# A change to a kernel

A Trainium2 kernel in raw Bass. Each change is traced through the code before it is run; then its result is given, and at the end why.

## The inputs

From the reference program:

~~~python
D_MODEL = 1024
BATCH = 1
SEQ = 512
DEPTH = 2
GRID_W = 64
CTX_LEN = 256
N_EVEN = (DEPTH + 1) // 2
N_ODD = DEPTH // 2
HEAD_DIM = 64
BLK = 128
POOL_WINDOWS = (2, 4, 8, 16)
POOL_GROUPS = 4
POOL_CH = D_MODEL // 2
POOL_GC = POOL_CH // POOL_GROUPS
B_HEADS = (D_MODEL // 2) // HEAD_DIM
B_KV = B_HEADS // 4
WINDOW = 128
AB_IN = POOL_CH + (B_HEADS + 2 * B_KV) * HEAD_DIM
C_HEADS = D_MODEL // HEAD_DIM
C_KV = C_HEADS // 4
C_IN = (C_HEADS + 2 * C_KV) * HEAD_DIM
D_FF = (8 * D_MODEL // 3) // 128 * 128
ROPE_BASE = 10000.0
EPS = 1e-6
NEG = -1e30
kernel_name = "hybrid_pool_window_global_convffn_dit"
_drawn_inputs = setup_inputs
def setup_inputs(seed: int = 0) -> dict:
    key = jax.random.key(seed)
    ks = jax.random.split(key, 24)
    f32 = jnp.float32
    D = D_MODEL
    def nrm(k, shape, s):
        return jax.random.normal(k, shape, f32) * s
    return {
        "x": nrm(ks[0], (BATCH, SEQ, D), 1.0),
        "c": nrm(ks[1], (BATCH, D), 1.0),
        "ctx": nrm(ks[2], (BATCH, CTX_LEN, D), 1.0),
        "c_ctx": nrm(ks[3], (D,), 1.0),
        "ada_w": nrm(ks[4], (DEPTH, D, 6 * D), 0.5 * D ** -0.5),
        "ada_b": nrm(ks[5], (DEPTH, 6 * D), 0.02),
        "mix_pre_g": 1.0 + nrm(ks[6], (DEPTH, D), 0.02),
        "mix_post_g": 1.0 + nrm(ks[7], (DEPTH, D), 0.02),
        "ffn_pre_g": 1.0 + nrm(ks[8], (DEPTH, D), 0.02),
        "ffn_post_g": 1.0 + nrm(ks[9], (DEPTH, D), 0.02),
        "ab_w_in": nrm(ks[10], (N_EVEN, D, AB_IN), D ** -0.5),
        "ab_w_out": nrm(ks[11], (N_EVEN, POOL_CH + B_HEADS * HEAD_DIM, D), D ** -0.5),
        "pool_w": nrm(ks[12], (N_EVEN, POOL_GROUPS, POOL_GC, POOL_GC), POOL_GC ** -0.5),
        "pool_scale": 1.0 + nrm(ks[13], (N_EVEN, POOL_CH), 0.1),
        "sink_logit": nrm(ks[14], (N_EVEN, B_KV, B_HEADS // B_KV), 0.5),
        "c_w_qkv": nrm(ks[15], (N_ODD, D, C_IN), D ** -0.5),
        "c_w_out": nrm(ks[16], (N_ODD, C_HEADS * HEAD_DIM, D), D ** -0.5),
        "c_q_g": 1.0 + nrm(ks[17], (N_ODD, HEAD_DIM), 0.02),
        "c_k_g": 1.0 + nrm(ks[18], (N_ODD, HEAD_DIM), 0.02),
        "ffn_w_up": nrm(ks[19], (DEPTH, D, 2 * D_FF), D ** -0.5),
        "ffn_conv_w": nrm(ks[20], (DEPTH, 3, 2 * D_FF), 3 ** -0.5),
        "ffn_conv_b": nrm(ks[21], (DEPTH, 2 * D_FF), 0.02),
        "ffn_w_down": nrm(ks[22], (DEPTH, D_FF, D), D_FF ** -0.5),
    }
def setup_inputs(seed=0):
    import zlib
    import numpy as np
    out = dict(_drawn_inputs(seed))
    spreads = {}
    factors = {'mix_pre_g': 7.853,
     'mix_post_g': 6.608,
     'ffn_pre_g': 5.258,
     'ffn_post_g': 7.096,
     'sink_logit': 8.0,
     'c_q_g': 8.0,
     'c_k_g': 8.0,
     'ffn_conv_b': 5.403}
    for name, (base, spread) in spreads.items():
        noise = np.random.default_rng([zlib.crc32(name.encode()), seed]).standard_normal(out[name].shape)
        drawn = base * np.exp(spread * noise) if base else spread * noise
        out[name] = __import__('jax').numpy.asarray(drawn.astype(out[name].dtype))
    for name, factor in factors.items():
        out[name] = (out[name] * factor).astype(out[name].dtype)
    return out
~~~

## The kernel

This version passes the check below. Parts that the changes do not touch are left out, as marked.

~~~python
from contextlib import ExitStack
import concourse.bass as bass
from concourse import mybir
F32 = mybir.dt.float32
F32R = mybir.dt.float32r
BF16 = mybir.dt.bfloat16
ALU = mybir.AluOpType
ACT = mybir.ActivationFunctionType
AX_X = mybir.AxisListType.X
P = 128
BANK = 512
D = 1024
KC = D // P
# ... lines 14 to 16 left out
TOK = SEQ + CTX
HD = 64
# ... lines 19 to 22 left out
UBUF = SEQ + CTX + 4 * PAD
# ... lines 24 to 32 left out
UNITS = {"proj0": 12, "out0": 8, "up0": 2 * FT, "down0": 2 * FT,
# ... lines 34 to 46 left out
PROJ = {
# ... lines 48 to 62 left out
def fill_ada():
    at = {}
# ... lines 65 to 67 left out
    at[slot] = [("P", 0, 0)]
# ... lines 69 to 72 left out
def fill_steps(l):
    if l == 0:
        at, slot = fill_ada()
# ... lines 76 to 84 left out
    at = {3 * u + 1: [("H", u, 0)] for u in range(4)}
# ... lines 86 to 93 left out
def attention_steps(groups, order, fill):
    steps, turned = [], []
# ... lines 96 to 102 left out
    for g in range(len(groups) + 1):
        n = len(groups[g - 1][2]) if g else 0
        at = {c * slots // n: c for c in range(n)}
# ... lines 106 to 132 left out
def hybrid_backbone_kernel(nc, x_in, c, ctx_in, c_ctx, ada_w, ada_b, mix_pre_g, mix_post_g, ffn_pre_g,
# ... lines 134 to 137 left out
    with es:
        cursor = [(nc.sbuf_base + 63) // 64 * 64]
        def sb(name, shape, dt=F32, at=None):
            size = 2 if dt == BF16 else 4
            for s in shape[1:]:
                size *= s
            size = (size + 63) // 64 * 64
            if at is None:
                at = cursor[0]
                cursor[0] += size
            t = nc.alloc_sbuf_tensor_at(name, shape, dt, offset=at)
            return t, at + size
# ... lines 150 to 153 left out
        hT_hi = keep("hT_hi", [P, KC, TOK], F32R)
        hT_lo = keep("hT_lo", [P, KC, TOK], F32R)
        raw = keep("raw", [P, RAW, 1024])
        split_at = cursor[0]
        w_hi = keep("w_hi", [P, 4, 1024], F32R)
        w_lo = keep("w_lo", [P, 4, 1024], F32R)
        ident = keep("ident", [P, P])
# ... lines 161 to 192 left out
        def ada_memory(tag, acc_at, slots_at, bias_at, post_at):
            acc = sb(f"ada_acc_{tag}", [P, 2, D], F32, acc_at)[0]
            slots = [sb(f"ada_w_{tag}{i}", [P, D], F32, o)[0] for i, o in enumerate(slots_at)]
# ... lines 196 to 199 left out
        start_w = [sb(f"start_w{i}", [P, 2, D], F32, o)[0]
                   for i, o in enumerate([region + 4 * 1024, region + 12 * 1024] + [xn_at + 6 * KB4 + i * 2 * KB4 for i in range(3)])]
# ... lines 202 to 209 left out
        v1, a = sb("v1", [P, ALL_T, C_KV, 2, HD], F32R, a)
        qkn_at = a
        qkn, a = sb("qkn", [P, BANK], F32, a)
        qka, a = sb("qka", [P, BANK], F32, a)
        qkb, a = sb("qkb", [P, BANK], F32, a)
        qks, a = sb("qks", [P, 1024], F32R, a)
        sq, a = sb("sq", [P, BANK], F32, a)
        qk_ss, a = sb("qk_ss", [P, 8], F32, a)
        qk_ms, a = sb("qk_ms", [P, 8], F32, a)
# ... lines 219 to 224 stand in the diff
        q0T, a = sb("q0T", [P, B_HEADS, TOK], F32R, region)
        k0T, a = sb("k0T", [P, 2, B_KV, TOK], F32R, a)
        v0, a = sb("v0", [P, ALL_T, B_KV, 2, HD], F32R, a)
        d0, a = sb("d0", [P, 2, UBUF], F32R, a)
        d1, _ = sb("d1", [P, 2, UBUF], F32R, a)
        d_hi, d_lo = ([d[:, i, :] for d in (d0, d1)] for i in range(2))
        sums, a = sb("sums", [P, 2, UBUF], F32, a)
        ubuf, a = sb("ubuf", [P, 4, UBUF], F32, a)
        assert a <= region + 4 * (C_HEADS * SEQ + 2 * C_KV * TOK + 2 * ALL_T * C_KV * HD)
# ... lines 234 to 246 left out
        ada0_at = region + 4 * (B_HEADS * TOK + 2 * B_KV * TOK + 2 * ALL_T * B_KV * HD)
# ... lines 248 to 275 left out
        ps = es.enter_context(nc.psum_tensor("ps", [P, 8, BANK], F32))
        psf = ps[:, :, :].rearrange("p b n -> p (b n)")
        def bank(n, width=BANK):
            return psf[:, n * BANK:n * BANK + width]
# ... lines 280 to 289 left out
        used = {k: sem(f"{k}_w_used") for k in UNITS if not k.startswith("out")}
        closed = {k: sem(f"{k}_closed") for k in ("pe", "act", "dve", "pool")}
        sems = {}
        def s(name):
            if name not in sems:
                sems[name] = sem(name)
            return sems[name]
# ... lines 297 to 302 left out
        def close(eng, name):
            eng.drain().then_inc(closed[name], 1)
# ... lines 305 to 309 left out
        def load_unit(sp, phase, m, src, width, turn=0, per_turn=0):
            n = FIRST_UNIT[phase] + m
            if n >= RAW:
                sp.wait_ge(lo_split, turn * per_turn + (n - RAW + 1))
            sp.dma_start(raw_view(n % RAW, src, width), src).then_inc(landed[n % RAW], 16)
# ... lines 315 to 319 left out
        def out_w(l, part, u, k0=0, k1=2):
# ... lines 321 to 328 left out
        def out_split_hi(act, l, u):
# ... lines 330 to 333 left out
            nc.scalar.activation(out_w(l, 0, u), four(raw[:, n % RAW, :]), ACT.Copy).then_inc(hi_split, 1)
# ... lines 335 to 339 left out
        def out_half0(pe, l, t, k, acc):
            tt = slice(t * P, (t + 1) * P)
# ... lines 342 to 345 left out
        def split_hi(act, phase, m, width, turn=0, per_turn=0, free=True):
            n = FIRST_UNIT[phase] + m
            act.wait_ge(landed[n % RAW], turn * (16 * per_turn // RAW) + 16 * (n // RAW + 1))
            if free:
                ring = RINGS[phase[:-1]]
                act.wait_ge(used[phase], turn * per_turn + (m - ring + 1))
            nc.scalar.activation(w_hi[:, unit_slot(phase, m), 0:width], raw[:, n % RAW, 0:width],
                                 ACT.Copy).then_inc(hi_split, 1)
        def split_lo(pool, phase, m, width, turn=0, per_turn=0, by=nc.gpsimd):
            n = FIRST_UNIT[phase] + m
            pool.wait_ge(hi_split, turn * per_turn + (n + 1))
            slot = unit_slot(phase, m)
            by.tensor_tensor(w_lo[:, slot, 0:width], raw[:, n % RAW, 0:width],
                                    w_hi[:, slot, 0:width].bitcast(F32), ALU.subtract).then_inc(lo_split, 1)
        def wait_split(pe, phase, m, turn=0, per_turn=0):
            pe.wait_ge(lo_split, turn * per_turn + (FIRST_UNIT[phase] + m + 1))
        def mm3(outp, s_hi, s_lo, m_hi, m_lo, first, last):
            nc.tensor.matmul(outp, s_hi, m_hi, start=first, stop=False, skip_group_check=True)
            nc.tensor.matmul(outp, s_hi, m_lo, start=False, stop=False, skip_group_check=True)
            return nc.tensor.matmul(outp, s_lo, m_hi, start=False, stop=last, skip_group_check=True)
        def setup_sync(sp):
            def ld(dst, src):
                sp.dma_start(dst, src).then_inc(rows_landed, 16)
            def ld_conv(dst, src):
                sp.dma_start(dst, src).then_inc(s("conv_landed"), 16)
# ... lines 371 to 383 left out
        def late_sync(sp):
            def ld(dst, src):
                sp.dma_start(dst, src).then_inc(late_landed, 16)
# ... lines 387 to 394 left out
        def setup_tensor(pe):
            pe.wait_ge(rows_landed, 16 * 6)
            for n, (t, r) in enumerate(((0, VEC_ROWS), (1, CONV_ROWS), (2, CONV_ROWS), (3, BIAS_ROWS))):
                if n == 1:
                    pe.wait_ge(s("conv_landed"), 16 * 4)
                nc.tensor.transpose(bank(n, r), vecs[0:r, t, :], ident[0:r, 0:r]).then_inc(s("rows_turned"), 1)
            close(pe, "pe")
        SETUP_DVE = 5
        def setup_vector(dve):
# ... lines 404 to 416 left out
            nc.vector.tensor_tensor(cstat[:, :, C_AT:C_AT + 2].rearrange("p k v -> p v k"),
                                    cols[:, 32:48].rearrange("p (v k) -> p v k", v=2),
                                    silu[:, 0, :].rearrange("p (v k) -> p v k", v=2), ALU.mult).then_inc(s("setup_dve"), 1)
# ... lines 420 to 435 left out
        def ada_load(sp, n, mem, l, rows, cols_, turn=0):
            sp.wait_ge(s("ada_mac"), turn * (2 * KC) + (START_MACS + 2 * (n - ADA_RING + 1)))
# ... lines 438 to 448 left out
        def ada_mac(dve, mem, n, k, turn=0):
            acc, slots = mem[0], mem[1]
            if k == 0:
                dve.wait_ge(s("ada_sum"), turn + (2 + n // KC))
            else:
                dve.wait_ge(s("ada_mac"), turn * (2 * KC) + (START_MACS + 2 * n))
            dve.wait_ge(s(f"ada_landed{n % ADA_RING}"), turn * (16 * KC // ADA_RING) + 16 * (n // ADA_RING + 3))
# ... lines 456 to 475 left out
        def ada_columns(dve, n, l, blocks, b):
            dve.wait_ge(s("ada_turned"), n)
            turned = bank(b, 2 * BANK).rearrange("p (k r) -> p r k", r=P)
            for i in blocks:
                sub, what = divmod(i, 3)
                for v in range(2):
                    src = turned[:, ada_row(l, i, v), :]
# ... lines 483 to 562 left out
        def x_rms(pool, tag, t):
            pool.wait_ge(s("norm_sq"), norm_base(tag, "sq") + t + 1)
# ... lines 565 to 569 left out
        def x_normed(dve, tag, t):
            dve.wait_ge(s("norm_rms"), norm_base(tag, "rms") + 2 * t + 2)
            nc.vector.tensor_scalar(xn[:, t, :], x[:, t, :], xrms[:, t:t + 1], None, ALU.mult).then_inc(s("norm_xn"), 1)
# ... lines 573 to 592 left out
        def late_vector(dve):
# ... lines 594 to 597 left out
            nc.vector.tensor_copy(ident_b[:, :], ident[:, :]).then_inc(s("late_dve"), 1)
            nc.vector.tensor_copy(mask_b[:, :, :], mask_f[:, :, :]).then_inc(s("late_dve"), 1)
            nc.vector.tensor_scalar(nsink[:, :], nsink[:, :], -1.0, None, ALU.mult).then_inc(s("late_dve"), 1)
# ... lines 601 to 604 left out
        def norm_vector(dve, tag, before, nt):
# ... lines 606 to 610 left out
            for k in range(KC):
                dve.wait_ge(s("norm_h32"), norm_base(tag, "h32") + ns * (k + 1))
                nc.vector.tensor_copy(hT_hi[:, k, 0:T], h32[:, k % 2, 0:T]).then_inc(s("norm_split"), 1)
                dve.wait_ge(s("norm_split"), norm_base(tag, "split") + 2 * k + 1)
                nc.vector.tensor_tensor(hT_lo[:, k, 0:T], h32[:, k % 2, 0:T], hT_hi[:, k, 0:T].bitcast(F32),
                                        ALU.subtract).then_inc(s("norm_split"), 1)
            close(dve, "dve")
        def norm_tensor(pe, tag, before, nt, b0, fill):
            after_phase(pe, before)
            ns = 2 if nt == ALL_T else 1
            for k in range(KC):
                if k >= 2:
                    pe.wait_ge(s("norm_h32"), norm_base(tag, "h32") + ns * (k - 1))
                for t in range(nt):
                    if k == 0 and t == 0:
                        pe.wait_ge(s("norm_xn"), norm_base(tag, "xn") + nt)
                    mm = nc.tensor.transpose(bank(b0 + 2 * (k % 2), 1024)[:, t * P:(t + 1) * P],
                                             xn[:, t, k * P:(k + 1) * P], ident[:, :])
# ... lines 629 to 635 left out
        def token_tiles(l):
            out = []
            for gi, (kind, _, w, nt, h0) in enumerate(PROJ[l]):
                if kind != "pool":
                    heads = w // HD if kind == "q" else w // HD // 2
                    out += [(gi, kind, t, heads, h0) for t in range(nt)]
            return out
        def rope_plan(l):
            base, n, tb, m = [], 0, [], 0
            for _, kind, _, heads, _ in token_tiles(l):
# ... lines 646 to 652 stand in the diff
            m = 0
            for _, c0, width, _, _ in PROJ[l]:
                for u in range(4):
                    src = w[2 * u * P:(2 * u + 2) * P, c0:c0 + width].rearrange("(k p) n -> p k n", p=P)
                    load_unit(sp, f"proj{l}", m, src, 2 * width)
# ... lines 658 to 667 stand in the diff
                pe.wait_ge(s("norm_split"), norm_base(tag, "split") + 2 * (k + 1))
                if k % 2 == 0:
                    wait_split(pe, phase, k // 2)
                slot, c0 = unit_slot(phase, k // 2), (k % 2) * width
                if kind == "pool":
                    for t0_, w in STREAMS:
# ... lines 674 to 680 stand in the diff
            return chunk
        def proj_tensor(pe, l):
            phase = f"proj{l}"
            base, tb = rope_plan(l)
            tiles = token_tiles(l)
            q_t = (q0T[:, :, :], qT[:, :].rearrange("p (h n) -> p h n", h=C_HEADS))[l]
            def turn(n):
# ... lines 688 to 694 stand in the diff
                    if nb >= 2:
# ... lines 696 to 702 stand in the diff
                def wv(part, k, c0, w):
                    slot = unit_slot(phase, m + k // 2)
                    return part[:, slot, (k % 2) * width + c0:(k % 2) * width + c0 + w]
                if kind == "pool":
                    for f in range(1, 4):
                        if f == 3:
                            pe.wait_ge(s("u_read"), 2)
                        for k in range(KC):
                            for c0, w in STREAMS:
                                mm = mm3(bank(U_BANK[f], 1024)[:, c0:c0 + w], wv(w_hi, k, f * P, P), wv(w_lo, k, f * P, P),
                                         hT_hi[:, k, c0:c0 + w], hT_lo[:, k, c0:c0 + w], k == 0, k == KC - 1)
                            if f == 3 and k in (1, 3, 5):
                                mm.then_inc(used[phase], 1)
                        mm.then_inc(s("u_done"), 1)
# ... lines 717 to 740 stand in the diff
                for f in windows:
                    pe.wait_ge(s("pool_d"), 2 * f + 2)
                    if f >= 2:
                        pe.wait_ge(s("pool_out"), 4 * (f - 1))
                    for v, (c0, w) in enumerate(STREAMS):
                        p0 = PADDED[v][0]
                        mm = mm3(bank(4 + 2 * (f % 2), 1024)[:, c0:c0 + w], pw_hi[:, f, :], pw_lo[:, f, :],
                                 d_hi[f % 2][:, p0:p0 + w], d_lo[f % 2][:, p0:p0 + w], True, True)
# ... lines 749 to 755 stand in the diff
        def proj_prefetch(l):
            def act_part(act, units):
                for m in units:
                    if m < 4:
                        split_hi(act, f"proj{l}", m, unit_width(l, m), free=False)
            def pool_part(pool):
                for m in range(4):
                    split_lo(pool, f"proj{l}", m, unit_width(l, m))
            return act_part, pool_part
        def proj_scalar(act, l, before):
            phase = f"proj{l}"
            base, tb = rope_plan(l)
            tiles = token_tiles(l)
            q_t = (q0T[:, :, :], qT[:, :].rearrange("p (h n) -> p h n", h=C_HEADS))[l]
            k_t = (k0T, kT)[l]
            v_hl = (v0, v1)[l]
            def read_turned(n):
                _, kind, t, heads, h0 = tiles[n]
                for b in range(tb[n + 1] - tb[n]):
                    nb = tb[n] + b
# ... lines 776 to 781 stand in the diff
                        src = bank(2 + nb % 2).rearrange("p (j a n) -> p j a n", j=2, a=2)
                        dst = k_t[:, :, 2 * b:2 * b + 2, tt].rearrange("p a j n -> p j a n")
                    nc.scalar.activation(dst, src, ACT.Copy).then_inc(s(f"turned_read{l}"), 1)
            after_phase(act, before)
            m, n = 4, 0
            for gi, (kind, _, width, nt, _) in enumerate(PROJ[l]):
                if kind == "pool":
                    for f in range(4):
                        if f == 3:
                            for i in range(3):
                                split_hi(act, phase, m, unit_width(l, m))
                                m += 1
                        act.wait_ge(s("u_done"), f + 1)
                        act.wait_ge(s("u_zeroed"), 1)
                        for v, (c0, w) in enumerate(STREAMS):
                            p0 = PADDED[v][0]
                            nc.scalar.activation(ubuf[:, f, p0:p0 + w], bank(U_BANK[f], 1024)[:, c0:c0 + w],
# ... lines 799 to 828 stand in the diff
                                                 ACT.Copy).then_inc(s(f"k_dup{l}"), 1)
                        n += 1
# ... lines 831 to 837 stand in the diff
                    for v, (c0, w) in enumerate(STREAMS):
                        nc.scalar.activation(hT_hi[:, f, c0:c0 + w], bank(4 + 2 * (f % 2), 1024)[:, c0:c0 + w],
                                             ACT.Copy, scale=cols[:, 48 + f:49 + f]).then_inc(s("pool_hi"), 1)
            close(act, "act")
        DIFFERENCE_AFTER = (0, 2, 7, 9)
        def window_sums(pool, windows):
            for f in windows:
                pool.wait_ge(s("u_read"), 2 * f + 2)
                src, reach = ubuf[:, f, :], 1
                for step in range(f + 1):
# ... lines 848 to 850 left out
                    if step == 0:
                        a, b = src[:, lo - 1:hi - 1], src[:, lo:hi]
                    else:
                        a, b = src[:, lo - h:hi - h], src[:, lo + h:hi + h]
# ... lines 855 to 859 left out
                    src = dst
                    reach += max(1, 2 ** step)
        def proj_pool(pool, l, before):
            phase = f"proj{l}"
            after_phase(pool, before)
            m, n = 4, 0
            tiles = token_tiles(l)
            base, _ = rope_plan(l)
            for gi, (kind, _, width, nt, _) in enumerate(PROJ[l]):
                if kind == "pool":
                    nc.gpsimd.memset(ubuf[:, :, :], 0.0).then_inc(s("u_zeroed"), 1)
                    for i in range(4):
                        split_lo(pool, phase, m, unit_width(l, m))
                        m += 1
# ... lines 874 to 884 stand in the diff
                        pool.wait_ge(s("qk_rms"), 2 * n + 1)
# ... lines 886 to 892 stand in the diff
            if l == 0:
                window_sums(pool, (2, 3))
            close(pool, "pool")
        def proj_vector(dve, l, before):
            base, _ = rope_plan(l)
            tiles = token_tiles(l)
            v_hl = (v0, v1)[l]
            steps = s(f"qk_steps{l}")
            after_phase(dve, before)
            if l:
                dve.wait_ge(s("gain_landed"), 2 * 16)
                nc.vector.tensor_scalar(qk_gain[:, 0, :], qk_gain[:, 0, :], SCALE, None, ALU.mult).then_inc(s("qk_tab"), 1)
                dve.wait_ge(s("qk_tab"), 1)
                for i in range(4):
                    nc.vector.tensor_tensor(qk_tab[:, i, :, :], rope[:, i % 2, :, :],
                                            qk_gain[:, i // 2, :].unsqueeze(1).broadcast_to([P, ALL_T, HD]),
                                            ALU.mult).then_inc(s("qk_tab"), 1)
# ... lines 910 to 940 stand in the diff
                for dst, tb_ in zip((a, b), tab):
                    nc.vector.tensor_tensor(dst, src, tb_.unsqueeze(1).broadcast_to([P, heads, HD]),
                                            ALU.mult).then_inc(steps, 1)
                at += 2
                dve.wait_ge(steps, at)
                half = HD // 2
                nc.vector.tensor_tensor(a[:, :, 0:half], a[:, :, 0:half], b[:, :, half:HD],
                                        ALU.subtract).then_inc(steps, 1)
# ... lines 949 to 959 stand in the diff
                    hi, lo = v[:, :, 0, 0, :], v[:, :, 1, 0, :]
                nc.vector.tensor_copy(hi, a).then_inc(steps, 1)
                dve.wait_ge(steps, at + 1)
                nc.vector.tensor_tensor(lo, a, hi.bitcast(F32), ALU.subtract).then_inc(steps, 1)
                assert at + 2 == base[n + 1]
                if l == 0 and n in DIFFERENCE_AFTER:
                    pool_difference(dve, DIFFERENCE_AFTER.index(n))
                if l == 0 and n == len(tiles) - 2:
# ... lines 968 to 976 left out
        def pool_difference(dve, f):
            acc = sums[:, f % 2, :]
            dve.wait_ge(s("win_sum"), (f + 1) * (f + 2) // 2)
            for v, (p0, w) in enumerate(PADDED):
                e = acc[:, p0:p0 + w]
                ends = e.rearrange("p (a n) -> p a n", n=PAD)[:, 0:w // PAD:w // PAD - 1, :]
                nc.vector.tensor_tensor(ends, ends, edge[:, f, :, :], ALU.mult).then_inc(s("pool_d32"), 1)
            dve.wait_ge(s("pool_d32"), 3 * f + 2)
            lo = PADDED[0][0]
            nc.vector.scalar_tensor_tensor(out=ubuf[:, f, lo:UBUF - PAD], in0=acc[:, lo:UBUF - PAD],
                                           scalar=1.0 / POOL_WINDOWS[f], in1=ubuf[:, f, lo:UBUF - PAD],
                                           op0=ALU.mult, op1=ALU.subtract).then_inc(s("pool_d32"), 1)
# ... lines 989 to 994 left out
        def pool_lo(dve, f):
            dve.wait_ge(s("pool_hi"), 2 * f + 2)
            for c0, w in STREAMS:
                nc.vector.scalar_tensor_tensor(out=hT_lo[:, f, c0:c0 + w], in0=bank(4 + 2 * (f % 2), 1024)[:, c0:c0 + w],
                                               scalar=cols[:, 48 + f:49 + f], in1=hT_hi[:, f, c0:c0 + w].bitcast(F32),
                                               op0=ALU.mult, op1=ALU.subtract).then_inc(s("pool_out"), 2)
# ... lines 1001 to 1011 left out
        O_BANK, FILL_BANK = 6, 7
# ... lines 1013 to 1071 left out
        def attn_tensor(pe, l, before):
            groups, steps, first = attn_setup(l)
            q_t = (q0T[:, :, :], qT[:, :].rearrange("p (h n) -> p h n", h=C_HEADS))[l]
            k_t = (k0T, kT)[l]
            v_hl = (v0, v1)[l]
# ... lines 1077 to 1141 left out
        def attn_scalar(act, l, before):
            groups, steps, first = attn_setup(l)
            after_phase(act, before)
            for kind, g, i in steps:
                if kind in "APZUWYHzu":
                    if kind == "H":
                        out_split_hi(act, l, g)
                    elif kind == "P":
                        act.wait_ge(s("ada0_mm"), ADA0_PAIRS)
                        nc.scalar.activation(ada0_part[:, :], bank(FILL_BANK), ACT.Copy).then_inc(s("ada0_part"), 1)
# ... lines 1152 to 1160 left out
                if kind == "E":
                    act.wait_ge(s(f"smax{l}"), h + 1)
                    W = len(keys) * P
# ... lines 1164 to 1169 left out
                elif kind == "T":
# ... lines 1171 to 1174 left out
                    nc.scalar.activation(pT_hi[:, cg % PT, :], bank(4 + cg % 2), ACT.Copy).then_inc(s(f"pT_hi{l}"), 1)
                elif kind == "O":
# ... lines 1177 to 1179 left out
                    src = ps[HD:P, O_BANK, :].rearrange("p (a b n) -> p a b n", a=2, b=2)
                    for odd in range(2):
                        nc.scalar.activation(o_low[64 * odd:64 * odd + 64, g % 2, :, :], src[:, :, odd, :],
                                             ACT.Copy).then_inc(s(f"o_read{l}"), 1)
            close(act, "act")
        def attn_vector(dve, l, before):
            groups, steps, first = attn_setup(l)
# ... lines 1187 to 1197 left out
            for kind, g, i in steps:
# ... lines 1199 to 1206 left out
                if kind == "S":
                    dve.wait_ge(s(f"scores{l}"), h + 1)
                    sc = scores(l, h, len(keys) * P)
                    if l == 0:
                        nc.vector.reduce_max(mx[:, h:h + 1], sc, AX_X).then_inc(s("smax_raw"), 1)
                        dve.wait_ge(s("smax_raw"), h + 1)
                        nc.vector.scalar_tensor_tensor(out=negm[:, h:h + 1], in0=mx[:, h:h + 1], scalar=-SCALE,
                                                       in1=nsink[:, GROUP * j + i:GROUP * j + i + 1],
                                                       op0=ALU.mult, op1=ALU.min).then_inc(s("smax0"), 1)
# ... lines 1216 to 1224 left out
                elif kind == "O":
# ... lines 1226 to 1228 left out
                    src = ps[0:HD, O_BANK, :].rearrange("p (a b n) -> p a b n", a=2, b=2)
                    for odd in range(2):
                        nc.vector.tensor_copy(o_tmp[64 * odd:64 * odd + 64, g % 2, :, :],
                                              src[:, :, odd, :]).then_inc(s(f"o_sum{l}"), 1)
# ... lines 1233 to 1236 left out
        def split_output(eng, l, groups, g):
# ... lines 1238 to 1245 left out
            tt = slice(n * P, (n + 1) * P)
# ... lines 1247 to 1250 left out
        def attn_pool(pool, l, before):
            groups, steps, first = attn_setup(l)
# ... lines 1253 to 1348 left out
        def out_tensor(pe, l, before, nt):
# ... lines 1350 to 1352 left out
            for i, (half, t) in enumerate(order):
# ... lines 1354 to 1358 left out
                for k in range(KC):
# ... lines 1360 to 1366 left out
                    tt = slice(t * P, (t + 1) * P)
# ... lines 1368 to 1405 left out
        def up_sync(sp, l):
            def turn(i, with_ada):
                for m in range(TURN):
                    c0 = (m // 2) * P + (m % 2) * DFF
                    src = ffn_w_up[l][:, bass.ds(i * (3 * P) + c0, P)].rearrange("(k p) n -> p k n", p=P)
                    load_unit(sp, f"up{l}", m, src, 1024, i, TURN)
                    if with_ada and m >= 2:
                        if m == 2:
                            after_phase(sp, 6)
                        for k in (2 * m - 4, 2 * m - 3):
                            ada_load(sp, k, beside_up, 1, slice(k * P, (k + 1) * P), bass.ds(i * D, D), i)
# ... lines 1417 to 1440 left out
        def up_tensor(pe, l, nt):
# ... lines 1442 to 1448 left out
            def turn(i, with_ada, first=0, ada_streams=1):
                for m in range(first, TURN):
                    wait_split(pe, phase, m, i, TURN)
                    pe.wait_ge(s(f"taps{l}"), i * TURN + (m + 1))
                    slot = unit_slot(phase, m)
                    acc = bank(2 * (m % 3), 1024)
                    for k in range(KC):
                        kk = slice(k * P, (k + 1) * P)
                        for c0, w in streams:
                            mm = mm3(acc[:, c0:c0 + w], w_hi[:, slot, kk], w_lo[:, slot, kk],
                                     hT_hi[:, k, c0:c0 + w], hT_lo[:, k, c0:c0 + w], k == 0, k == KC - 1)
                    mm.then_inc(used[phase], 1)
                if with_ada:
                    pe.wait_ge(s("ada_mac"), i * (2 * KC) + (START_MACS + 2 * KC))
                    pe.wait_ge(s("ada_selector"), i * 2 + 2)
                    for v in range(ada_streams):
                        for half in range(2):
                            mm = nc.tensor.matmul(ps[96:128, 6 + half, :], select_v[:, v, :],
                                                  beside_up[0][:, v, half * BANK:(half + 1) * BANK],
                                                  start=False, stop=True, skip_group_check=True)
                    mm.then_inc(s("ada_sum"), 1)
# ... lines 1470 to 1476 left out
        def up_scalar(act, l, before, nt):
# ... lines 1478 to 1482 left out
            def turn(i, last):
                for m in range(TURN):
                    b = m % 2
                    col = i * 3 + (m // 2 + b * FT)
                    act.wait_ge(used[phase], i * TURN + (m + 1))
                    act.wait_ge(s(f"gated{l}") if b else s(f"gelu{l}"), i * 3 + (m // 2 + 1))
                    nc.scalar.activation((conv_a, conv_b)[b][:, 0:T], bank(2 * (m % 3), 1024)[:, 0:T], ACT.Identity,
                                         bias=convb[:, l, bass.ds(col, 1)],
                                         scale=convw[l][:, 1, bass.ds(col, 1)]).then_inc(s(f"center{l}"), 1)
                    if not (last and m >= TURN - 3):
                        split_hi(act, phase, m + 3, 1024, i, TURN)
                    else:
                        split_hi(act, f"down{l}", m - (TURN - 3), BANK, free=False)
                    if not b:
                        act.wait_ge(s(f"taps{l}"), i * TURN + (m + 4))
                        act.wait_ge(s(f"gated{l}"), i * 3 + (m // 2 + 1))
                        nc.scalar.activation(gelu[:, 0:T], conv_a[:, 0:T], ACT.Gelu_apprx_tanh).then_inc(s(f"gelu{l}"), 1)
# ... lines 1500 to 1515 left out
        def up_vector(dve, l, before, nt):
# ... lines 1517 to 1521 left out
            def turn(i, with_ada):
                if with_ada:
                    dve.wait_ge(s("ada_sum"), i + 2)
                    for v in range(2):
                        nc.vector.tensor_copy(select_v[:, v, :], select[:, bass.ds(i * 2 + (22 - v), 32)]
                                              ).then_inc(s("ada_selector"), 1)
                for m in range(TURN):
                    b = m % 2
                    col = i * 3 + (m // 2 + b * FT)
                    dve.wait_ge(s(f"center{l}"), i * TURN + (m + 1))
                    cv = (conv_a, conv_b)[b]
                    acc = bank(2 * (m % 3), 1024)
                    for c0, w in streams:
                        nc.vector.scalar_tensor_tensor(out=cv[:, c0 + 1:c0 + w], in0=acc[:, c0:c0 + w - 1],
                                                       scalar=convw[l][:, 0, bass.ds(col, 1)], in1=cv[:, c0 + 1:c0 + w],
                                                       op0=ALU.mult, op1=ALU.add).then_inc(s(f"tap0_{l}"), 1)
                    for v, (c0, w) in enumerate(streams):
                        dve.wait_ge(s(f"tap0_{l}"), i * (TURN * ns) + (m * ns + v + 1))
                        op = nc.vector.scalar_tensor_tensor(out=cv[:, c0:c0 + w - 1], in0=acc[:, c0 + 1:c0 + w],
                                                            scalar=convw[l][:, 2, bass.ds(col, 1)], in1=cv[:, c0:c0 + w - 1],
                                                            op0=ALU.mult, op1=ALU.add)
                        if v == ns - 1:
                            op.then_inc(s(f"taps{l}"), 1)
                    if b:
                        dve.wait_ge(s(f"taps{l}"), i * TURN + (m + 4))
                        dve.wait_ge(s(f"gelu{l}"), i * 3 + (m // 2 + 2))
                        nc.vector.tensor_tensor(act_g[:, bass.ds(i * 3 + m // 2, 1), 0:T].rearrange("p a n -> p (a n)"),
                                                gelu[:, 0:T], conv_b[:, 0:T], ALU.mult).then_inc(s(f"gated{l}"), 1)
                    if l == 0 and not with_ada and m == 1:
                        dve.wait_ge(s("ada_sum"), 8)
                        nc.vector.tensor_copy(gate_rows[96:128, :], psf[96:128, 6 * BANK:8 * BANK])
                    if with_ada and m < 4:
                        for k in (2 * m, 2 * m + 1):
                            ada_mac(dve, beside_up, k, k, i)
# ... lines 1556 to 1560 left out
        def down_sync(sp, l):
            for half in range(2):
# ... lines 1563 to 1565 left out
                with sp.Fori(0, DTURNS) as i:
                    for m in range(3):
                        src = ffn_w_down[l][bass.ds(i * (3 * P) + m * P, P), half * BANK:(half + 1) * BANK]
                        load_unit(sp, f"down{l}", half * FT + m, src, BANK, i, 3)
        def down_tensor(pe, l, before, nt):
# ... lines 1571 to 1573 left out
            def unit(i, m, half, first, last, tiles):
                slot = unit_slot(phase, m)
                for t in tiles:
                    if half and first:
                        pe.wait_ge(s(f"{tag}_y0"), t + 1)
                    tt = slice(t * P, (t + 1) * P)
# ... lines 1580 to 1611 left out
        def down_split(act, l, nt, half, m, i=0):
# ... lines 1613 to 1681 left out
        def _(sp):
# ... lines 1683 to 1703 left out
        def _(pe):
# ... lines 1705 to 1717 left out
        def _(act):
# ... lines 1719 to 1730 left out
        def _(pool):
# ... lines 1732 to 1743 left out
        def _(dve):
# ... lines 1745 to 1756 left out
def shape_constants():
    import numpy as np
    ident = np.eye(P, dtype=np.float32)
# ... lines 1760 to 1794 left out
~~~

## The check

Each version is built for the chip and then run in the instruction-level simulator with its race detector on. The run must end, and the outputs must be finite and agree with the reference within bounds. A version can fail by a data race, a semaphore race, a deadlock, NaN or inf, wrong values, a read of memory that it has not written, or a refusal by the build. The simulator fills memory that was never written with NaN and refuses most reads of bytes that still belong to an earlier tile.

## Change 1, to the kernel above

~~~diff
--- before.py
+++ after.py
@@ -219,6 +219,7 @@
         qk_r, a = sb("qk_r", [P, 8], F32, a)
         tops.append(a)
         qk_gain, a = sb("qk_gain", [P, 2, HD], F32, max(tops[2:]))
+        qks_b, a = sb("qks_b", [P, 1024], F32R, a)
         tops.append(a)
         qk_tab, b = sb("qk_tab", [P, 4, ALL_T, HD], F32, gate_at)
         assert b <= region
@@ -646,7 +647,7 @@
                 base.append(n)
                 tb.append(m)
                 n += 6 + (2 if l else 0) + (kind == "kv")
-                m += 2 if (l or kind == "q") else 1
+                m += 2 if kind == "q" else 1
             return base + [n], tb + [m]
         def proj_sync(sp, l):
             w = (ab_w_in, c_w_qkv)[l][0]
@@ -658,10 +659,19 @@
                     m += 1
         def unit_width(l, m):
             return 2 * PROJ[l][m // 4][2]
-        def acc_free_steps(l, kind):
-            return (2 if l else 2) + (kind == "kv")
+        def acc_free_steps(kind):
+            return 2 + (kind == "kv")
         U_BANK = (6, 0, 2, 6)
-        ACC_BANK = (0, 6)
+        ACC_BANKS = ((0, 1), (6, 7, 4, 5, 0, 1))
+        TURN_LAG = (1, 3)
+        def acc_at(l, n, width=BANK):
+            return bank(ACC_BANKS[l][n % len(ACC_BANKS[l])], width)
+        def qks_at(l, n):
+            return (qks, qks_b)[n % 2] if l else qks
+        def tile_batches(l, gi, nt):
+            if l == 0 or gi == 2:
+                return [[t] for t in range(nt)]
+            return [[t] for t in range(nt - 2)] + [[nt - 2, nt - 1]]
         def proj_first(pe, l, tag):
             phase, (kind, _, width, _, _) = f"proj{l}", PROJ[l][0]
             def chunk(k):
@@ -674,7 +684,7 @@
                         mm = mm3(bank(U_BANK[0], 1024)[:, t0_:t0_ + w], w_hi[:, slot, c0:c0 + P], w_lo[:, slot, c0:c0 + P],
                                  hT_hi[:, k, t0_:t0_ + w], hT_lo[:, k, t0_:t0_ + w], k == 0, k == KC - 1)
                 else:
-                    mm = mm3(bank(ACC_BANK[l], width), hT_hi[:, k, 0:P], hT_lo[:, k, 0:P],
+                    mm = mm3(acc_at(l, 0, width), hT_hi[:, k, 0:P], hT_lo[:, k, 0:P],
                              w_hi[:, slot, c0:c0 + width], w_lo[:, slot, c0:c0 + width], k == 0, k == KC - 1)
                 if k == KC - 1:
                     mm.then_inc(s("u_done" if kind == "pool" else f"acc_done{l}"), 1)
@@ -688,7 +698,7 @@
                 _, kind, _, heads, _ = tiles[n]
                 blocks = heads if kind == "q" else 2 * heads
                 pe.wait_ge(s(f"qk_steps{l}"), base[n + 1])
-                if kind == "kv":
+                if kind == "kv" and l == 0:
                     pe.wait_ge(s(f"k_dup{l}"), n + 1)
                 for b in range(tb[n + 1] - tb[n]):
                     nb = tb[n] + b
@@ -696,7 +706,7 @@
                         pe.wait_ge(s(f"turned_read{l}"), nb - 1)
                     for i in range(4):
                         mm = nc.tensor.transpose(bank(2 + nb % 2)[:, i * P:(i + 1) * P],
-                                                 qks[:, (4 * b + i) * P:(4 * b + i + 1) * P].bitcast(F32), ident[:, :])
+                                                 qks_at(l, n)[:, (4 * b + i) * P:(4 * b + i + 1) * P].bitcast(F32), ident[:, :])
                     mm.then_inc(s(f"qk_turned{l}"), 1)
             m = n = 0
             for gi, (kind, _, width, nt, _) in enumerate(PROJ[l]):
@@ -717,24 +727,30 @@
                     pe.drain().then_inc(used[phase], 1)
                     pe.wait_ge(s("u_read"), 4)
                 else:
-                    for t in range(nt):
-                        if n >= 2:
-                            pe.wait_ge(s(f"qk_steps{l}"), base[n - 2] + acc_free_steps(l, tiles[n - 2][1]))
-                        for k in range(KC) if gi or t else ():
-                            if t == 0 and k % 2 == 0:
+                    for batch in tile_batches(l, gi, nt):
+                        ahead = len(ACC_BANKS[l])
+                        for i in range(len(batch)):
+                            if n + i >= ahead:
+                                old = n + i - ahead
+                                free = base[old + 1] if l else base[old] + acc_free_steps(tiles[old][1])
+                                pe.wait_ge(s(f"qk_steps{l}"), free)
+                        for k in range(KC) if gi or batch != [0] else ():
+                            if batch[0] == 0 and k % 2 == 0:
                                 wait_split(pe, phase, m + k // 2)
-                            tt = slice(t * P, (t + 1) * P)
-                            mm = mm3(bank(ACC_BANK[l] + n % 2, width), hT_hi[:, k, tt], hT_lo[:, k, tt],
-                                     wv(w_hi, k, 0, width), wv(w_lo, k, 0, width), k == 0, k == KC - 1)
-                            if t == nt - 1 and k in (1, 3, 5):
-                                mm.then_inc(used[phase], 1)
-                        if gi or t:
-                            mm.then_inc(s(f"acc_done{l}"), 1)
-                        if l == 0 and n == 1:
-                            pe.wait_ge(s("u_read"), 6)
-                        if n >= 1:
-                            turn(n - 1)
-                        n += 1
+                            for i, t in enumerate(batch):
+                                tt = slice(t * P, (t + 1) * P)
+                                mm = mm3(acc_at(l, n + i, width), hT_hi[:, k, tt], hT_lo[:, k, tt],
+                                         wv(w_hi, k, 0, width), wv(w_lo, k, 0, width), k == 0, k == KC - 1)
+                                if t == nt - 1 and k in (1, 3, 5):
+                                    mm.then_inc(used[phase], 1)
+                                if k == KC - 1:
+                                    mm.then_inc(s(f"acc_done{l}"), 1)
+                        for _ in batch:
+                            if l == 0 and n == 1:
+                                pe.wait_ge(s("u_read"), 6)
+                            if n >= TURN_LAG[l]:
+                                turn(n - TURN_LAG[l])
+                            n += 1
                     pe.drain().then_inc(used[phase], 1)
                 m += 4
             def pool_products(windows):
@@ -749,7 +765,8 @@
                     mm.then_inc(s("pool_mm"), 1)
             if l == 0:
                 pool_products((0, 1))
-            turn(n - 1)
+            for late in range(n - TURN_LAG[l], n):
+                turn(late)
             if l == 0:
                 pool_products((2, 3))
             close(pe, "pe")
@@ -776,6 +793,13 @@
                     act.wait_ge(s(f"qk_turned{l}"), nb + 1)
                     src = bank(2 + nb % 2).rearrange("p (i n) -> p i n", i=4)
                     tt = slice(t * P, (t + 1) * P)
+                    if kind == "kv" and l:
+                        for part in range(2):
+                            for copy in range(2):
+                                mm = nc.scalar.activation(k_t[HD * copy:HD * copy + HD, part, :, tt],
+                                                          src[HD * part:HD * part + HD, :, :], ACT.Copy)
+                        mm.then_inc(s(f"turned_read{l}"), 1)
+                        continue
                     if kind == "q":
                         dst = q_t[:, h0 + 4 * b:h0 + 4 * b + 4, tt]
                     else:
@@ -799,30 +823,37 @@
                                                  ACT.Copy).then_inc(s("u_read"), 1)
                 else:
                     for t in range(nt):
-                        if gi < 2 and t == nt - 1:
+                        if l == 0 and gi < 2 and t == nt - 1:
                             split_hi(act, phase, m, unit_width(l, m))
                             m += 1
+                        if l and gi < 2 and t == nt - 2:
+                            for i in range(3):
+                                split_hi(act, phase, m, unit_width(l, m))
+                                m += 1
                         act.wait_ge(s(f"acc_done{l}"), n + 1)
                         heads = tiles[n][3]
                         if l:
                             if n:
-                                act.wait_ge(s(f"qk_steps{l}"), base[n - 1] + 1 + (tiles[n - 1][1] == "kv"))
-                            nc.scalar.activation(sq[:, 0:heads * HD], bank(ACC_BANK[l] + n % 2, heads * HD),
+                                act.wait_ge(s(f"qk_steps{l}"), base[n - 1] + 1)
+                            nc.scalar.activation(sq[:, 0:heads * HD], acc_at(l, n, heads * HD),
                                                  ACT.Square).then_inc(s("qk_sq"), 1)
+                            if gi < 2 and t == nt - 2:
+                                split_hi(act, phase, m, unit_width(l, m))
+                                m += 1
                         if kind == "kv":
-                            nc.scalar.activation(v_hl[:, t, :, 0, :], bank(ACC_BANK[l] + n % 2)[:, heads * HD:2 * heads * HD]
+                            nc.scalar.activation(v_hl[:, t, :, 0, :], acc_at(l, n)[:, heads * HD:2 * heads * HD]
                                                  .rearrange("p (j d) -> p j d", d=HD),
                                                  ACT.Copy).then_inc(s(f"v_hi{l}"), 1)
-                        if n:
-                            read_turned(n - 1)
-                        if gi < 2 and t == nt - 2:
+                        if n >= TURN_LAG[l]:
+                            read_turned(n - TURN_LAG[l])
+                        if l == 0 and gi < 2 and t == nt - 2:
                             for i in range(2):
                                 split_hi(act, phase, m, unit_width(l, m))
                                 m += 1
-                        if gi < 2 and t == nt - 1:
+                        if l == 0 and gi < 2 and t == nt - 1:
                             split_hi(act, phase, m, unit_width(l, m))
                             m += 1
-                        if kind == "kv":
+                        if kind == "kv" and l == 0:
                             act.wait_ge(s(f"qk_steps{l}"), base[n + 1])
                             kk = qks[:, 0:heads * 4 * HD].rearrange("p (i d n) -> p i d n", d=2, n=HD)
                             nc.scalar.activation(kk[:, :, 1, :], kk[:, :, 0, :].bitcast(F32),
@@ -831,7 +862,8 @@
                 if kind == "pool":
                     split_hi(act, phase, m, unit_width(l, m))
                     m += 1
-            read_turned(n - 1)
+            for late in range(n - TURN_LAG[l], n):
+                read_turned(late)
             if l == 0:
                 for f in range(4):
                     act.wait_ge(s("pool_mm"), f + 1)
@@ -874,11 +906,7 @@
                     window_sums(pool, (0, 1))
                 elif l:
                     for t in range(nt):
-                        if gi < 2 and t == nt - 1:
-                            for i in range(3):
-                                split_lo(pool, phase, m, unit_width(l, m))
-                                m += 1
-                        pool.wait_ge(s(f"qk_steps{l}"), base[n] + 1 + (kind == "kv"))
+                        pool.wait_ge(s(f"qk_steps{l}"), base[n] + 1)
                         heads = tiles[n][3]
                         nc.gpsimd.tensor_scalar(qk_ms[:, 0:heads], qk_ss[:, 0:heads], 1.0 / HD, EPS, ALU.mult,
                                                 ALU.add).then_inc(s("qk_rms"), 1)
@@ -886,7 +914,7 @@
                         nc.gpsimd.tensor_tensor(qk_r[:, 0:heads], qk_ms[:, 0:heads], minus_half[:, 0:heads],
                                                 ALU.pow).then_inc(s("qk_rms"), 1)
                         n += 1
-                if kind != "pool" and gi < 2:
+                if l == 0 and kind != "pool" and gi < 2:
                     while m < 4 * (gi + 2):
                         split_lo(pool, phase, m, unit_width(l, m))
                         m += 1
@@ -910,31 +938,33 @@
                 dve.wait_ge(s("qk_tab"), 5)
             for n, (gi, kind, t, heads, h0) in enumerate(tiles):
                 W = heads * HD
-                src = bank(ACC_BANK[l] + n % 2, W).rearrange("p (h d) -> p h d", d=HD)
+                src = acc_at(l, n, W).rearrange("p (h d) -> p h d", d=HD)
                 at = base[n]
                 if n:
                     dve.wait_ge(steps, at)
-                if kind == "kv":
+                def v_lo():
                     dve.wait_ge(s(f"v_hi{l}"), n + 1)
-                    nc.vector.tensor_tensor(v_hl[:, t, :, 1, :], bank(ACC_BANK[l] + n % 2)[:, W:2 * W]
+                    nc.vector.tensor_tensor(v_hl[:, t, :, 1, :], acc_at(l, n)[:, W:2 * W]
                                             .rearrange("p (j d) -> p j d", d=HD),
                                             v_hl[:, t, :, 0, :].bitcast(F32), ALU.subtract).then_inc(steps, 1)
-                    at += 1
-                else:
-                    dve.wait_ge(s(f"acc_done{l}"), n + 1)
                 if l:
+                    nt = PROJ[l][gi][3]
+                    if gi < 2 and t == nt - 2:
+                        for m in range(4 * gi + 4, 4 * gi + 7):
+                            split_lo(dve, f"proj{l}", m, unit_width(l, m), by=nc.vector)
                     dve.wait_ge(s("qk_sq"), n + 1)
                     nc.vector.reduce_sum(qk_ss[:, 0:heads], sq[:, 0:W].rearrange("p (h d) -> p h d", d=HD),
                                          AX_X).then_inc(steps, 1)
-                    dve.wait_ge(s("qk_rms"), 2 * n + 2)
-                    nrm = qkn[:, 0:W].rearrange("p (h d) -> p h d", d=HD)
-                    nc.vector.tensor_tensor(nrm, src, qk_r[:, 0:heads].unsqueeze(2).broadcast_to([P, heads, HD]),
-                                            ALU.mult).then_inc(steps, 1)
-                    at += 2
-                    dve.wait_ge(steps, at)
-                    src = nrm
+                    at += 1
+                    if gi < 2 and t == nt - 2:
+                        split_lo(dve, f"proj{l}", 4 * gi + 7, unit_width(l, 4 * gi + 7), by=nc.vector)
                     tab = [qk_tab[:, 2 * (kind == "kv") + i, t, :] for i in range(2)]
                 else:
+                    if kind == "kv":
+                        v_lo()
+                        at += 1
+                    else:
+                        dve.wait_ge(s(f"acc_done{l}"), n + 1)
                     tab = [rope[:, i, t, :] for i in range(2)]
                 a = qka[:, 0:W].rearrange("p (h d) -> p h d", d=HD)
                 b = qkb[:, 0:W].rearrange("p (h d) -> p h d", d=HD)
@@ -949,11 +979,21 @@
                 nc.vector.tensor_tensor(a[:, :, half:HD], a[:, :, half:HD], b[:, :, 0:half],
                                         ALU.add).then_inc(steps, 1)
                 at += 2
+                if l:
+                    if kind == "kv":
+                        v_lo()
+                        at += 1
+                    dve.wait_ge(s("qk_rms"), 2 * n + 2)
+                    dve.wait_ge(steps, at)
+                    nc.vector.tensor_tensor(a, a, qk_r[:, 0:heads].unsqueeze(2).broadcast_to([P, heads, HD]),
+                                            ALU.mult).then_inc(steps, 1)
+                    at += 1
                 dve.wait_ge(steps, at)
-                if n:
-                    dve.wait_ge(s(f"qk_turned{l}"), rope_plan(l)[1][n])
-                if kind == "q":
-                    v = qks[:, 0:2 * W].rearrange("p (h a d) -> p h a d", a=2, d=HD)
+                buffers = 2 if l else 1
+                if n >= buffers:
+                    dve.wait_ge(s(f"qk_turned{l}"), rope_plan(l)[1][n - buffers + 1])
+                if kind == "q" or l:
+                    v = qks_at(l, n)[:, 0:2 * W].rearrange("p (h a d) -> p h a d", a=2, d=HD)
                     hi, lo = v[:, :, 0, :], v[:, :, 1, :]
                 else:
                     v = qks[:, 0:4 * W].rearrange("p (h a c d) -> p h a c d", a=2, c=2, d=HD)
~~~

### Trace

1. The hunks, in order.
- `qks_b`: 4096 bytes per partition, placed after `qk_gain`.
- `rope_plan`: a layer-1 kv tile now has one turned batch instead of two.
- `ACC_BANKS`, `TURN_LAG`, `acc_at`, `qks_at`, `tile_batches`: layer 1 rotates accumulators over banks 6,7,4,5,0,1, turns lag by 3, and the last two tiles of groups 0 and 1 form one batch.
- `proj_first`: accumulator by `acc_at(l, 0)`.
- `turn`: no `k_dup` wait in layer 1; the source alternates `qks`/`qks_b`.
- PE loop: batches, the `free` wait, and `turn(n - TURN_LAG[l])`, with `used` drained after the group; a tail of late turns.
- `read_turned`: four copies per layer-1 kv batch.
- ACT loop: layer-1 splits moved to `t == nt - 2`, three before the accumulator wait and one after Square; reads lag by 3.
- Pool: layer-1 `split_lo` removed, `qk_steps` wait changed.
- DVE: layer-1 `split_lo` added, rope before normalisation, `v_lo` moved later, double-buffered `qks`.

2. Step counts in layer 1. Does `assert at + 2 == base[n + 1]` hold? A q tile does one reduce, two rope products, subtract and add, and one normalising product, so `at = base[n]+6`; two more give 8. A kv tile adds `v_lo`: 9. `rope_plan` gives `6 + 2 + (kind == "kv")`. The assert closes it.

3. Accumulator reuse. Tile 6 takes bank 6 again and waits `base[1]`, that is, all of DVE's tile 0. That includes the rope products that read the bank, and the reduce that follows ACT's Square. For kv, `v_lo` is inside the count and follows `v_hi`. Banks 0 and 1, first used at tiles 4 and 5, come after `proj_first` has waited on every `norm_split`, and those splits follow the reads of the norm's transposes; banks 4 and 5, first used at tiles 2 and 3, come after the norm's `after_phase`. Closed.

4. Buffer reuse of `qks`. DVE tile 2 waits `rope_plan(l)[1][1]` = `tb[1]`, all turned batches of tile 0, before writing `qks` again. Tile 3 waits `tb[2]` for `qks_b`. Closed.

5. New K copy. Each of four heads gives a 128-column block [hi | lo] in `qks`, so the transpose has hi on partitions 0-63 and lo on 64-127. `src[HD * part:HD * part + HD]` goes to both halves of `k_t[..., part, ...]`. Four blocks are one bank and one batch, matching `m += 1`. ScalarE is strict FIFO per the Trainium skill's TensorE page, so the last copy's increment stands for the four. Closed.

6. Weight splits. DVE now makes `w_lo`. Group 0 waits `hi_split` for units 4-6 at tile `nt-2`, and ACT supplies them once `used` reaches 1, 2, 3. Those come from the batch's k = 1, 3, 5, which need nothing of DVE's current tile. The order of groups in `PROJ[1]` is left out. The layout of `c_w_qkv`, with 16 query heads followed by K and V, suggests q, q, kv. `qT` holds `SEQ` columns, so a q group has 4 tiles, and kv has 6. `RINGS` is left out too; `w_hi` has four slots and `proj_prefetch` fills units 0-3 without a wait, so the ring is 4.

7. Group 0, batch n = 2,3. PE multiplies both, giving `used` 1, 2, 3, then `turn(0)` after n = 3. Batches nb = 0,1 have no `turned_read` wait. The drain brings `used` to 4. Meanwhile ACT at tile 2 does three splits, Square(2), then `split_hi` of unit 7, which waits `used >= 4`. That arrives. ACT's tile 3 then does `read_turned(0)`. Closed for the first group.

8. Group 1, with tiles 4-7 and `m` = 8 on ACT. Does the same split come free? PE's singles: n = 4 does `turn(1)`, n = 5 does `turn(2)`. ACT after Square(4) reads tile 1, after Square(5) reads tile 2, so `turned_read` = 6.
   At tile 6 ACT waits `used` 5, 6, 7 for units 8, 9, 10; the batch [2,3] (n = 6,7) supplies these. Its own `free` waits, `base[1]` and `base[2]`, are met. ACT runs Square(6), then immediately:
   `if gi < 2 and t == nt - 2: split_hi(act, phase, m, ...)` with m = 11. It waits `used >= 11 - 4 + 1 = 8`.

9. Where does the eighth `used` come from? Group 0 gives 4, the batch gives 7, and the eighth is `pe.drain().then_inc(used[phase], 1)` after the batch's turns. PE must first finish `turn(3)` and `turn(4)`.
   - `turn(3)`: nb = 6,7 waits `turned_read >= 5` and `>= 6`. Both are met.
   - `turn(4)`: its `qk_steps` wait `base[5]` is met by DVE's tile 4. Its first batch nb = 8 waits `turned_read >= 7`, which needs the first batch of tile 3 read.

10. Who reads tile 3? `read_turned(n - TURN_LAG[l])` on ACT at n = 6, which stands after the `split_hi` of unit 11 in program order. ACT waits for `used` 8 before it can read tile 3; PE waits for `turned_read` 7 before it can drain and raise `used` to 8. No other line raises either semaphore. DVE then stops too, since its split of unit 11 waits on `hi_split`. The old code put its last `split_hi` after `read_turned`, which the diff's removed and added lines show. This is a cycle on every schedule.

11. Does it depend on the group order? With kv first (nt 6, one batch each) the second group's batch is n = 8,9; `turn(6)` has nb = 6,7, and nb = 7 needs `turned_read >= 6`, tile 5, read only after the blocked split at ACT's tile 8: the same cycle. Only with kv in the middle does it escape: `turn(6)` has nb = 10 and needs 9 reads, through tile 4, which were done at tile 7.

12. A second place: the kv tile in layer 1. ACT copies `v_hi` from the accumulator bank after Square, while DVE, freed by `qk_sq`, runs the reduce and then reads the same bank for rope with no wait on `v_hi`. The old order ran `v_lo`, and so its wait, first. The Trainium skill's PSUM page counts ScalarE and VectorE reads of one bank and quadrant as a collision. This one depends on timing and, with kv last, comes after the cycle.

13. Pool's new wait `base[n] + 1` is the reduce, and `qk_r` is consumed after `qk_rms >= 2n+2`; reduce(n+1) follows in DVE after tile n's steps. Closed. The space total for `qks_b` cannot be formed.

14. Ranking: the ACT/PE cycle in layer 1's second projection group is certain with q, q, kv or kv, q, q, and is met before kv if kv is last. The unordered bank reads are only possible. The forecast is a deadlock between ACT's `used >= 8` and PE's `turned_read >= 7`.

Verdict before the run: it deadlocks (chance of passing: 10 in 100).

### Result

The version failed with a data race.

~~~text
PsumBankConflict: PSUM bank conflict (core 0): DVE READ(ps) and the earlier Activation READ(ps) both use PSUM bank 6, partitions 0-31, and nothing orders them: the earlier instruction is Activation instruction #545 and engine DVE is only synchronized with Activation instructions through #544.
Prior Instruction I-8356 : ACT Activation out=[dt.float32r@v1_103_set:[[3072, 128], [128, 4], [1, 64]]] in=[dt.float32@ps_set+3328:[[4096, 128], [1, 256]], 0, 1, 0] func=ActivationFunctionType.Copy  update:S[v_hi1]++1
Current Instruction I-11953 : DVE TensorTensor out=[dt.float32@qka_105_set:[[512, 128], [1, 256]]] in=[dt.float32@ps_set+3072:[[4096, 128], [1, 256]], dt.float32@qk_tab_114_set+768:[[1536, 128], [0, 4], [1, 64]]] op=AluOpType.mult  update:S[qk_steps1]++1
~~~

## Trying a fix

Step 12: Activation #545 is the `v_hi1` copy at ps+3328, the current instruction the rope product at ps+3072, `qk_tab`+768: kv tile 0, bank 6, so kv comes first. DVE must await `v_hi1` before rope. Step 11's kv-first cycle needs `read_turned` before the last split.

~~~diff
--- before.py
+++ after.py
@@ -838,7 +838,4 @@
                             nc.scalar.activation(sq[:, 0:heads * HD], acc_at(l, n, heads * HD),
                                                  ACT.Square).then_inc(s("qk_sq"), 1)
-                            if gi < 2 and t == nt - 2:
-                                split_hi(act, phase, m, unit_width(l, m))
-                                m += 1
                         if kind == "kv":
                             nc.scalar.activation(v_hl[:, t, :, 0, :], acc_at(l, n)[:, heads * HD:2 * heads * HD]
@@ -847,4 +844,7 @@
                         if n >= TURN_LAG[l]:
                             read_turned(n - TURN_LAG[l])
+                        if l and gi < 2 and t == nt - 2:
+                            split_hi(act, phase, m, unit_width(l, m))
+                            m += 1
                         if l == 0 and gi < 2 and t == nt - 2:
                             for i in range(2):
@@ -959,4 +959,6 @@
                     if gi < 2 and t == nt - 2:
                         split_lo(dve, f"proj{l}", 4 * gi + 7, unit_width(l, 4 * gi + 7), by=nc.vector)
+                    if kind == "kv":
+                        dve.wait_ge(s(f"v_hi{l}"), n + 1)
                     tab = [qk_tab[:, 2 * (kind == "kv") + i, t, :] for i in range(2)]
                 else:
~~~

The wait puts ACT's `v_hi` read before DVE's rope reads; ACT reaches that copy without new help from DVE's tile. Reading tile 5 before unit 11 gives `turned_read` 6, so `turn(6)` and the drain raise `used` to 8. In group 0, `read_turned(1)` needs only `turn(1)`, whose inputs are complete. No count changes. The memory under `qks_b` and left-out users of the banks remain the main risk. Chance of passing: 80 in 100.

The patched version passed the check.

The pass confirms that the added `v_hi1` wait, with the moved split, clears the race, and that the whole run ends. It is a cure: DVE waits on the copy's own completion. Given up are the overlap of a kv tile's first rope product with the V copy, and the early split of units 7 and 11, now behind `read_turned`. The `v_hi1` wait was not tested alone, so the cycle stays unproven by a run, and the patched version was not run on a chip.

## Why change 1 failed

The deciding rule is on the Trainium skill's PSUM page: ScalarE and VectorE must not access one bank and quadrant at once, even for two reads of disjoint columns. Before the change the work now in `v_lo()`, with its `v_hi` wait, ran first in a kv tile, and layer 1's rope read `qkn` instead of PSUM. Layer 0 still calls `v_lo()` first.

On a chip, overlap would raise `PSUM_COLLISION` and could corrupt either read. Whether these two overlap in time is not run.

The second fault, found by tracing and not shown by a run, falls under another rule: an engine must not wait for a count that its peer raises only after work that the engine itself does later in program order.

The trace in hindsight. Step 12 found this race but said that it depends on timing, and step 14 called it only possible, ranked it after the cycle and forecast a deadlock. The checker needs only a missing order.

Step 6 caused the misranking: it said the layout "suggests q, q, kv". The removed layer-1 wait `pe.wait_ge(s(f"k_dup{l}"), n + 1)` uses the global tile number, although only kv tiles raise `k_dup`. The `v_hi` wait has the same form. Both require kv tiles to be n = 0 to 5, so the race comes at tile 0. Steps 8 to 10 therefore traced a cycle on the wrong tiles, and step 7 treated group 0 as four tiles.

Step 11's kv-first arithmetic holds. ACT at n = 8 waits for `used` 8 before reading tile 5. PE's `turn(6)` needs `turned_read` 6 before its drain. The wait for `used` 8 rests on a ring of four, which step 6 infers, since `RINGS` is left out. No run reached that deadlock, since the race stopped the first one. The patched version lacks it, because ACT reads tile 5 before it waits to split unit 11.

To carry over. When a change moves a step that carries a wait behind a new direct PSUM read, check that read against every other engine's access to the same bank, reads included. When faults compete for first place, recover the tile order from waits that use a global index.
